# A change to a kernel

A Trainium2 kernel in Tile. Each change is traced through the code before it is run; then its result is given, and at the end why.

## The inputs

From the reference program:

~~~python
D_MODEL = 2048
BATCH = 1
SEQ = 512
DEPTH = 2
N_MIXERS = 2
N_ATTN_LAYERS = (DEPTH + 1) // 2
N_RWKV_LAYERS = DEPTH // 2
N_VRES_LAYERS = max(N_RWKV_LAYERS - 1, 0)
DA_HEAD_DIM = 128
DA_VALUE_DIM = 2 * DA_HEAD_DIM
DA_HEADS = D_MODEL // DA_VALUE_DIM
DA_WIDTH = DA_HEADS * DA_VALUE_DIM
DA_IN_COLS = 4 * DA_WIDTH
ROPE_THETA = 10000.0
Q_BLOCK = 128
RW_HEAD_DIM = 64
RW_HEADS = D_MODEL // RW_HEAD_DIM
RW_WIDTH = RW_HEADS * RW_HEAD_DIM
DECAY_RANK = max(32, int(round(1.8 * D_MODEL ** 0.5 / 32)) * 32)
ICLR_RANK = max(32, int(round(1.8 * D_MODEL ** 0.5 / 32)) * 32)
VRES_RANK = max(32, int(round(1.3 * D_MODEL ** 0.5 / 32)) * 32)
RW_IN_COLS = 4 * RW_WIDTH + DECAY_RANK + ICLR_RANK
RW_SPLITS = [RW_WIDTH, 2 * RW_WIDTH, 3 * RW_WIDTH, 4 * RW_WIDTH, 4 * RW_WIDTH + DECAY_RANK]
GN_EPS = 64e-5
NORM_EPS = 1e-6
kernel_name = "hybrid_diffattn_rwkv7_interleaved"
F32 = jnp.float32
~~~

The reference program's inputs, by name, type and shape:

~~~text
x: float32 [1, 512, 2048]
positions: int32 [1, 512]
norm_w: float32 [2, 2048]
da_w_in: float32 [1, 2048, 8192]
da_q_gain: float32 [1, 128]
da_k_gain: float32 [1, 128]
da_lam_q1: float32 [1, 128]
da_lam_k1: float32 [1, 128]
da_lam_q2: float32 [1, 128]
da_lam_k2: float32 [1, 128]
da_subln_w: float32 [1, 256]
da_w_out: float32 [1, 2048, 2048]
rw_w_in: float32 [1, 2048, 8384]
rw_mu: float32 [1, 8384]
rw_w0: float32 [1, 2048]
rw_decay_up: float32 [1, 96, 2048]
rw_a0: float32 [1, 2048]
rw_iclr_up: float32 [1, 96, 2048]
rw_k_k: float32 [1, 2048]
rw_k_a: float32 [1, 2048]
rw_r_k: float32 [1, 32, 64]
rw_gn_w: float32 [1, 2048]
rw_gn_b: float32 [1, 2048]
rw_w_out: float32 [1, 2048, 2048]
rw_vres_down: float32 [0, 2048, 64]
rw_vres_mu: float32 [0, 64]
rw_v0: float32 [0, 2048]
rw_vres_up: float32 [0, 64, 2048]
~~~

## The kernel

This version passes the check below. Parts that the changes do not touch are left out, as marked.

~~~python
import math
from contextlib import ExitStack
import numpy as np
import concourse.bacc as _bacc
import concourse.bass as bass
import concourse.tile as tile
from concourse import mybir
from concourse._compat import with_exitstack
from concourse.bass_utils import run_bass_kernel_spmd
from concourse.masks import make_identity
F32 = mybir.dt.float32
F32R = mybir.dt.float32r
# ... lines 13 to 19 left out
P = 128
D = 2048
T = 512
KT = D // P
# ... lines 24 to 30 left out
AHEAD, SCAN, SOLVE = 2000, 3000, 4000
def ahead(offset):
    def deco(f):
        def g_(g, *a, **k):
            with g.tc.high_priority(offset=offset):
# ... lines 36 to 52 left out
def load_w(g, raw, part, k0, ks, queue=None):
    w, c = part
    with g.tc.issue_after(g.last) if g.last and not queue else ExitStack():
        ld = (queue or g.nc.sync).dma_start(out=raw[:, ks.start : ks.stop], in_=w[c][:, k0 + ks.start : k0 + ks.stop])
    g.last = ld.ins if g.last and not queue else g.last
    return ld.ins
def add_w(g, raw, part, k0):
    w, c = part
    return g.nc.gpsimd.dma_start(out=raw[:], in_=w[c][:, k0 : k0 + KG], accum_op=ALU.add).ins
@urgent
def split_w(g, parts, kg, cols, k0, raw=None, fine=False, turn=None):
# ... lines 64 to 71 left out
    for ks in [slice(k, k + 1) for k in range(kg)] if fine else [slice(0, kg)]:
        k = k0 + ks.start
        with ExitStack() as after:
            for ins in g.made[-1] if turn and g.made else ():
                after.enter_context(g.tc.issue_after(ins))
            a = nc.scalar.copy(hi[:, ks], raw[:, ks])
            d = nc.vector.tensor_sub(lo[:, ks], raw[:, ks], hi[:, ks].bitcast(F32))
        if turn:
            turn(ks.stop - ks.start, a.ins, d.ins)
# ... lines 81 to 91 left out
class Chain:
# ... lines 93 to 95 left out
    def step(self, g):
        with g.tc.high_priority(offset=SCAN):
            self.wait = next(self.steps, None)
        for on, done in enumerate((g.state, g.copied)):
            if done and g.later and g.later[0][0] == on:
                with g.tc.issue_after(done.ins):
                    g.later.pop(0)[1]()
        g.state = g.copied = None
        if self.wait is None:
            g.chains.remove(self)
    def finish(self, g):
        while self.wait is not None:
            with g.tc.issue_after(g.m.ins):
                self.step(g)
def tick(g, m):
    g.m = m
    if g.chains:
        c = g.chains[0]
        c.wait -= 1
        if c.wait <= 0:
            with g.tc.issue_after(m.ins):
                c.step(g)
def unit_tok(g, aH, aL, parts, cols, npp=NT, more=None, late=True, turn=None, behind=None):
# ... lines 119 to 123 left out
    for k0 in range(0, KT, KG):
# ... lines 125 to 129 left out
        for i, (k, t) in enumerate(order):
# ... lines 131 to 134 left out
            with g.tc.issue_after(behind) if behind and not m else ExitStack():
# ... lines 136 to 192 left out
def copy_out(g, dst, ps):
    with g.tc.high_priority(offset=AHEAD):
        for d, p in zip(dst, ps):
            m = g.nc.scalar.copy(d, p[:])
    return m.ins
# ... lines 198 to 240 left out
def head_vg(g, h, vg, G):
# ... lines 242 to 252 left out
    g.gated = ta.ins, gd.ins
    return V, VL, G
def attention(g, h, qkT, qkL, sq, V, VL, G, gap, rows=None, keys=()):
# ... lines 256 to 309 left out
    def turn_y(t):
# ... lines 311 to 335 left out
        for c, (hh, hl) in enumerate(last):
            nc.scalar.activation(hh[:, ts], pv[:, c], AF.Copy, scale=g.subw[:, c : c + 1])
            g.rowsplit = nc.vector.scalar_tensor_tensor(hl[:, ts], pv[:, c], g.subw[:, c : c + 1],
                                                        hh[:, ts].bitcast(F32), ALU.mult, ALU.subtract).ins
    for i in range(NT + 3):
# ... lines 341 to 344 left out
        if i < NT + 2:
            yield 12
# ... lines 347 to 354 left out
        if i == 0 and keys:
            yield 7
            turn_qk(*keys[0])
            yield 9
            turn_qk(*keys[1], "pc")
            yield max(gap - 28, 6)
        else:
            yield gap - 12
    if rows is not None:
        rows += last
def split_row(g, yr):
# ... lines 366 to 369 left out
    g.rowsplit = nc.vector.tensor_sub(hl[:], yr, hh[:].bitcast(F32)).ins
    return hh, hl
def split_rows(g, src, tags, bufs, n=KT, late=KT, behind=()):
    out = []
    for k in range(n):
        yr = g.work.tile([P, T], F32, name="yr", tag=tags[k % len(tags)], bufs=bufs)
        g.nc.sync.dma_start(out=yr[:], in_=src[k * P : (k + 1) * P, :])
        with ExitStack() as after:
            for ins in behind if k >= late else ():
                after.enter_context(g.tc.issue_after(ins))
# ... lines 380 to 383 left out
def input_sums(g, pairs, late):
# ... lines 385 to 410 left out
    for k in range(NH4):
        (a, b), (c, d) = [(pairs[k][:, i, 0:256], pairs[k][:, i, 256:512]) for i in range(2)]
        if late:
            with g.tc.high_priority(offset=SCAN if k < 2 else 0):
# ... lines 415 to 428 left out
def take(g, acc, ps, op=ALU.add, of=None):
    with g.tc.high_priority(offset=SCAN):
        for a, p, o in zip(acc, ps, of or acc):
            g.nc.vector.tensor_tensor(out=a, in0=o, in1=p[:], op=op)
def unit_head(g, aps, h, t1s, sq, turned):
# ... lines 434 to 442 left out
    def load(i, k0, parts):
        pool, tag, bufs = (g.work, "Te", 1) if i == N - 1 else (g.wraw, "wraw", 3)
        raw = pool.tile([P, KG, 512], F32, name="wraw", tag=tag, bufs=bufs)
        g.loaded = load_w(g, raw, parts, k0 + i * KG, slice(0, KG))
        return raw
    def split(raw):
# ... lines 449 to 453 left out
    def products(out, lhs, raw, start=False, end=False):
        wt = split(raw)
# ... lines 456 to 464 left out
    def all_groups(out, lhs, raw, start=False, end=False, then=None, also=None):
        added = None
        for i in range(N):
# ... lines 468 to 472 left out
            for x, k0, n in adds:
                with g.tc.issue_after(added) if added else ExitStack():
                    added = add_w(g, x, k0[0], k0[1] + n * KG)
    def s4(out, keep, start=False, end=False):
        def raw(i):
            keep.append(load(i, NH4, c2))
            if last and i == 0:
                g.reloaded = g.loaded
# ... lines 481 to 531 left out
class Rows:
    def __init__(self, pairs, i):
        self.pairs, self.i = pairs, i
    def __getitem__(self, k):
        return self.pairs[k][self.i]
NS = 6
PLACES = {"11": (0, 0), "12": (0, 1), "21": (1, 0), "22": (1, 1)}
def sum_forms(g, src, i, rows, homes):
    nc = g.nc
    for r, k0 in zip(rows, (i * KG, NS + i * KG)):
        if isinstance(src, list):
            for k in range(KG):
                with g.tc.issue_after(g.rowsplit):
                    nc.vector.tensor_add(r[:, k], *(x[:].bitcast(F32) for x in src[k0 + k]))
        else:
            with g.tc.issue_after(g.begun):
# ... lines 548 to 550 left out
    for nm, o, x, y, op in (("S1", d, b, d, ALU.subtract), ("S3", b, a, b, ALU.subtract),
                            ("S2", d, d, a, ALU.subtract), ("S4", c, c, d, ALU.add)):
        with g.tc.issue_after(g.rowsplit):
# ... lines 554 to 569 left out
def seven(g, w, load, rows, sums, c1, c2, acc, Ts, banks, done, begin=None):
# ... lines 571 to 592 left out
    def take(nm, ps, op=ALU.add):
        with g.tc.high_priority(offset=SCAN):
# ... lines 595 to 655 left out
def layer0(g, aps):
    nc, tc = g.nc, g.tc
    lx = ExitStack()
    g.lc = lx.enter_context(tc.tile_pool(name="lc0", bufs=1))
    with ExitStack() as cx:
        g.work = cx.enter_context(tc.tile_pool(name="work", bufs=2))
        t1_tile = lambda: g.work.tile([P, 512], F32, name="t1", tag="t1", bufs=4)
        pairs = [g.work.tile([P, 2, T], F32, name="pair", tag=tag, bufs=1)
                 for tag in ("acc1", "G", "V", "VL", "Ta", "Tb", "Tc", "Td")]
        xT = [p[:, i] for i in range(2) for p in pairs]
        ss = g.const.tile([P, NT], F32, name="ss0")
        def load_x(k, n):
            for k in range(k, k + n):
                with tc.issue_after(g.last) if g.last else ExitStack():
                    g.last = nc.sync.dma_start(out=xT[k], in_=aps["xT"][:, k]).ins
# ... lines 671 to 673 left out
        def warm_up(n, m=None):
            for _ in range(n):
                with tc.issue_after(m) if m else ExitStack():
                    m = nc.tensor.matmul(warm[:, :P], g.ident[:], g.ident[:], start=True, stop=True).ins
            return m
        with tc.high_priority(offset=AHEAD):
            g.first += [(g.wraw.tile([P, 2, 512], F32, name="wraw", tag="wraw"), i == 0) for i in range(3)]
            g.prm_a = g.const.tile([P, 32], F32, name="norms")
            first = nc.scalar.dma_start(out=xT[0], in_=aps["xT"][:, 0]).ins
            with tc.issue_after(first):
                first = nc.scalar.dma_start(out=g.prm_a[:], in_=aps["norm_w"]).ins
# ... lines 685 to 688 left out
            with tc.issue_after(first):
# ... lines 690 to 699 left out
        def turn(n, a, d):
            for k in range(len(g.hH), len(g.hH) + n):
                with tc.high_priority(offset=AHEAD), tc.issue_after(a), tc.issue_after(d):
# ... lines 703 to 708 left out
        for cb, tags in enumerate((("qkL",), ("sA2",), ("sC2",), ("qkL",))):
            n = NT // len(tags)
            xs = []
            for i, tag in enumerate(tags):
                xr = g.work.tile([P, n, 512], F32, name=f"x{cb}", tag=tag, bufs=1)
                with tc.issue_after(g.made[(7, 10, 15, 15)[cb]][0]):
# ... lines 715 to 717 left out
            for t in range(NT):
                junk = g.work.tile([P, 512], F32, name="junkx", tag="al", bufs=1)
                with tc.issue_after(g.made[12 + t][0] if cb == 0 else copied):
                    nc.scalar.activation(junk[:], xs[t], AF.Square, accum_out=sc[:, t, cb : cb + 1])
        nc.vector.reduce_sum(ss[:], sc[:], AX.X)
        nc.vector.tensor_scalar(ss[:], ss[:], 1.0 / D, EPS, ALU.mult, ALU.add)
# ... lines 724 to 729 left out
        masked = nc.gpsimd.affine_select(out=g.mask[:], in_=g.mask[:], compare_op=ALU.is_ge, fill=NEG,
                                base=(NT - 1) * P, pattern=[[-1, T]], channel_multiplier=1).ins
        with tc.issue_after(g.made[9][0]), tc.issue_after(g.made[9][1]):
            with tc.issue_after(masked):
                rope_tables(g, aps)
        with tc.issue_after(copied), tc.issue_after(g.made[-1][1]), tc.issue_after(masked):
# ... lines 736 to 738 left out
        with tc.issue_after(g.made[9][1]):
            nc.vector.tensor_scalar(g.subw[:], g.subw[:], 0.5 * (1.0 - LAMBDA_INIT), None, ALU.mult)
        before = None
        for h in range(NH):
# ... lines 743 to 747 left out
            def keys(n, t1s=t1s, qkT=qkT):
                for t in range(n):
                    turn_qk(g, t1s, *qkT, t)
                    if t < n - 1:
                        yield 20
# ... lines 753 to 755 left out
            else:
# ... lines 757 to 759 left out
                input_sums(g, pairs, False)
# ... lines 761 to 767 left out
                input_sums(g, pairs, True)
# ... lines 769 to 775 left out
        for k in range(KT - 2):
            rows.append([g.hp.tile([P, T], F32R, name=n, tag=n) for n in ("hH", "hL")])
            for x, d in zip(rows[k], g.ys):
                with tc.issue_after(g.reloaded):
                    loaded = nc.sync.dma_start(out=x[:].bitcast(F32), in_=d[k * P : (k + 1) * P, :]).ins
# ... lines 781 to 787 left out
        def new_x(cb):
            xq = g.work.tile([P, NT, 512], F32, name="xq", tag=("sA", "sB", "qkL", "qkT")[cb], bufs=1)
            with tc.issue_after(loaded):
# ... lines 791 to 794 left out
        def store_x(cb, t):
            xr = xs[cb][:, t, :]
            junk = g.work.tile([P, 512], F32, name="junkx", tag="a", bufs=1)
            with tc.high_priority(offset=SCAN if cb > 1 else 0):
# ... lines 799 to 836 left out
        def normalise(half):
            with tc.high_priority(offset=SOLVE if half.start else 0):
                nc.vector.reduce_sum(ss[:, half], g.ssx[:, half], AX.X)
                nc.vector.tensor_scalar(ss[:, half], ss[:, half], 1.0 / D, EPS, ALU.mult, ALU.add)
# ... lines 841 to 844 left out
        def more_h(n, m):
            for k in range(len(g.hH), min(n, KT)):
                xq, c0 = xs[k // 4], k % 4 * P
                ps = g.ps.tile([P, 512], F32, name="xT", tag="pa", bufs=2)
                for t in range(NT):
                    if c0 == 0 and t >= 2:
                        scale(k // 4, t)
                    with tc.issue_after(m.ins) if m else ExitStack():
                        nc.tensor.transpose(ps[:, t * P : (t + 1) * P], xq[:, t, c0 : c0 + P], g.ident[:])
                with tc.high_priority(offset=AHEAD):
                    make_h(g, ps[:], KT + k)
        def half_h(k, half, m, bank=(g.ps, "pa", 2)):
            ps = bank[0].tile([P, 512], F32, name="xT", tag=bank[1], bufs=bank[2])
            for i in range(2):
                xq, c0 = xs[(k + i) // 4], (k + i) % 4 * P
                for t in range(2):
# ... lines 861 to 863 left out
                    with tc.issue_after(m.ins) if m else ExitStack():
                        nc.tensor.transpose(ps[:, at : at + P], xq[:, tt, c0 : c0 + P], g.ident[:])
            for i in range(2):
                with tc.high_priority(offset=AHEAD if half else SOLVE):
# ... lines 868 to 908 left out
def make_h(g, ps, col, k=None, half=None):
# ... lines 910 to 918 left out
    return m.ins, d.ins
# ... lines 920 to 951 left out
C = 64
NC_ = T // C
HALF = 32
# ... lines 955 to 958 left out
def rwkv_consts(g, aps):
# ... lines 960 to 963 left out
    with g.tc.issue_after(g.made[-1][0]):
        for t, n in ((pb, "rw_cols"), (g.mu, "rw_mu_cols"), (g.mut, "rw_mu_lora")):
            nc.scalar.dma_start(out=t[:], in_=aps[n])
    yield 10
    g.omu = c.tile([P, 64], F32, name="omu")
    g.omut = c.tile([RK, 2], F32, name="omut")
    with g.tc.issue_after(g.gated[1]):
# ... lines 971 to 983 left out
        nc.vector.tensor_copy(o[C:], g.prm[second][C:])
        g.prm[nm] = o
    yield 8
def rwkv_masks(g):
    nc, c = g.nc, g.lc
    g.rmask = c.tile([P, NC_, C], BF16, name="rmask")
    nc.gpsimd.memset(g.rmask[:], 1.0)
    nc.gpsimd.memset(g.rmask[:, :, 0:1], 0.0)
    g.TT = [c.tile([P, NC_, 2, C], F32, name=f"TT{i}") for i in range(2)]
    for TT in g.TT:
        nc.gpsimd.memset(TT[:], 0.0)
    g.hdec = c.tile([P, 1], F32, name="hdec")
    nc.gpsimd.memset(g.hdec[:], -0.5 * DECAY)
    bones = g.work.tile([P, P], F32, name="bones", tag="X", bufs=1)
    nc.gpsimd.memset(bones[:], 0.0)
    nc.gpsimd.memset(bones[0:C, 0:C], 1.0)
    nc.gpsimd.memset(bones[C:P, C:P], 1.0)
    g.ones = c.tile([P, P], F32R, name="ones")
    nc.vector.tensor_copy(g.ones[:], bones[:])
LAG = 2
class Pair:
    pass
def mus(g, i, j):
    n = i * 16 + j
    return g.mu[:, n : n + 1], g.omu[:, n : n + 1]
def sum_channels(g, out, ones, x):
    h, l = x
    g.nc.tensor.matmul(out, ones, h[:], start=True, stop=False)
    g.nc.tensor.matmul(out, ones, l[:], start=False, stop=True)
def stage1(g, j, k, up):
    nc, w = g.nc, g.work
    p = Pair()
    col = lambda n: g.prm[n][:, j : j + 1]
    ch = lambda ap: ap.rearrange("p (c t) -> p c t", c=NC_)
    th = []
    for i, nm in enumerate(("hw0", "ha0")):
        (uH, uL), (xH, xL) = up, g.dwda[i]
        ps = g.ps.tile([P, 512], F32, name="pt", tag="pb", bufs=2)
        mm3(nc, ps[:], uH[:, i, :], uL[:, i, :], xH[:], xL[:], True, True)
        o = w.tile([P, T], F32, name=f"th{i}", tag=f"th{i}", bufs=1)
        nc.scalar.activation(o[:], ps[:], AF.Tanh, bias=col(nm), scale=0.5)
        th.append(o)
    lw, tha = th
    nc.scalar.activation(lw[:], lw[:], AF.Identity, bias=g.hdec[:], scale=-0.5 * DECAY)
    l = w.tile([P, NC_, C], F32, name="l", tag="l", bufs=1)
    m = g.small.tile([P, NC_], F32, name="m", tag="m", bufs=3)
    p.E = w.tile([P, NC_, C + 1], F32, name="E", tag="E", bufs=1)
    p.gam = g.small.tile([P, NC_], F32, name="gam", tag="gam", bufs=3)
    p.AR = w.tile([P, NC_, 2, C], F32, name="AR", tag="AR", bufs=3)
    p.BK = w.tile([P, NC_, 2, C], F32, name="BK", tag="BK", bufs=1)
    p.f = w.tile([P, T], F32, name="f", tag="f", bufs=1)
    def decays():
        nc.vector.tensor_tensor_scan(l[:].rearrange("p c t -> p (c t)"), g.rmask[:].rearrange("p c t -> p (c t)"),
                                     lw[:], 0.0, ALU.mult, ALU.add)
        nc.vector.tensor_scalar(m[:], l[:, :, C - 1], 0.5, None, ALU.mult)
        nc.vector.tensor_sub(l[:], l[:], m[:, :, None].to_broadcast([P, NC_, C]))
    def exponentials():
        nc.scalar.activation(p.E[:, :, 0], m[:], AF.Exp, scale=-1.0)
        nc.scalar.activation(p.E[:, :, 1:], l[:], AF.Exp)
        nc.scalar.activation(l[:], l[:], AF.Exp, scale=-1.0)
        nc.scalar.activation(p.f[:], tha[:], AF.Identity, bias=col("omka"), scale=col("hka"))
    def queries():
        nc.vector.tensor_mul(p.f[:], p.f[:], k[:])
        nc.vector.scalar_tensor_tensor(p.AR[:, :, 0, :], ch(k[:]), col("nkk"), p.E[:, :, 0:C], ALU.mult, ALU.mult)
        nc.vector.tensor_mul(l[:], ch(k[:]), l[:])
    def scales():
        for i in range(2):
            nc.scalar.activation(p.BK[:, :, i, :], ch(tha[:]), AF.Identity, bias=col(f"bk_b{i}"),
                                 scale=col(f"bk_s{i}"))
    def keys():
        nc.vector.tensor_mul(p.BK[:], p.BK[:], l[:, :, None, :].to_broadcast([P, NC_, 2, C]))
        p.k2 = w.tile([P, T], F32, name="k2", tag="k2", bufs=1)
        nc.scalar.activation(p.k2[:], k[:], AF.Square, scale=col("kk"))
        nc.vector.tensor_add(p.gam[:, 0 : NC_ - 1], m[:, 0 : NC_ - 1], m[:, 1:NC_])
        nc.scalar.activation(p.gam[:, 0 : NC_ - 1], p.gam[:, 0 : NC_ - 1], AF.Exp)
    g.later += [(0, decays), (1, exponentials), (0, queries), (1, scales), (1, keys)]
    return p
def stage2(g, j, r, p):
    nc = g.nc
    while g.later:
# ... lines 1064 to 1072 stand in the diff
    for t in range(NT):
        nc.tensor.matmul(ps[t * 32 : t * 32 + 32, :P], g.ones[:, C - 16 : C + 16].bitcast(F32),
                         p.k2[:, t * P : (t + 1) * P], start=True, stop=True, tile_position=(0, t * 32))
    ss = w.tile([P, P], F32, name="ssl", tag="ssl", bufs=1)
    with g.tc.high_priority(offset=SOLVE):
        nc.scalar.copy(ss[:], ps[:, :P])
        for h in range(2):
            nc.sync.dma_start(
                out=g.ltd[j % 2, :, h, :, HALF, :].rearrange("b (q c) t -> q c b t", q=NT),
                in_=ss[16 * h : P : 32, :].rearrange("q (c b t) -> q c b t", c=2, b=2))
    p.G = w.tile([P, NC_, 2, 2, C], F32, name="G1", tag="G1", bufs=2)
    p.BKT = w.tile([P, NC_, P], F32, name="BKT", tag="BKT", bufs=2)
    halves = []
    for c0, tag in ((0, "pb"), (4, "pc")):
        gp = [g.ps.tile([P, 512], F32, name="gp", tag=tag, bufs=2) for _ in range(2)]
        halves.append((c0, gp))
        for i in range(4):
            for h, r_ in ((0, slice(0, C)), (1, slice(C, P))):
                m = nc.tensor.matmul(gp[h][:, i * P : (i + 1) * P], BK[r_, c0 + i, :, :], p.AR[r_, c0 + i, :, :],
                                     start=True, stop=True)
    if before:
        with g.tc.issue_after(m.ins):
            before.step(g)
    for c0, gp in halves:
        for h in range(2):
            nc.scalar.copy(p.G[:, c0 : c0 + 4, :, h, :], gp[h][:].rearrange("p (u x t) -> p u x t", u=4, x=2))
    with g.tc.high_priority(offset=SOLVE if j == D // P - 1 else 0):
        for half in range(2):
            for h in range(2):
                q0 = h * C + half * HALF
                nc.sync.dma_start(
                    out=g.ltd[j % 2, half, h, :, 0:HALF].rearrange("c s t -> s c t"),
                    in_=p.G[q0 : q0 + HALF, :, 0, h, half * HALF : (half + 1) * HALF])
def mask_gram(g, p, h):
    nc = g.nc
    for r_ in [slice(h * C, h * C + C)]:
        nc.gpsimd.affine_select(out=p.G[r_, :, 0, 1 - h, :], in_=p.G[r_, :, 0, 1 - h, :], compare_op=ALU.is_ge,
                                fill=0.0, base=-1, pattern=[[0, NC_], [1, C]], channel_multiplier=-1)
        nc.gpsimd.affine_select(out=p.G[r_, :, 1], in_=p.G[r_, :, 1], compare_op=ALU.is_ge, fill=0.0, base=0,
                                pattern=[[0, NC_], [0, 2], [1, C]], channel_multiplier=-1)
def turn_keys(g, p, c0):
    nc = g.nc
    ps = g.ps.tile([P, 512], F32, name="pt", tag="pb", bufs=2)
    for i in range(4):
        nc.tensor.transpose(ps[:, i * P : (i + 1) * P], p.BK[:, c0 + i].rearrange("p s t -> p (s t)"), g.ident[:])
    nc.scalar.copy(p.BKT[:, c0 : c0 + 4], ps[:].rearrange("p (c k) -> p c k", c=4))
@ahead(SOLVE)
def t_solve(g, j, p, split):
    nc, w = g.nc, g.work
    NQ = HALF // NG
    LT = w.tile([P, HALF + 1, HALF], F32, name="LT", tag="LT", bufs=1)
    Tm = w.tile([P, NQ, HALF], F32, name="Tm", tag="Tm", bufs=1)
    tmp = w.tile([P, NQ * HALF], F32, name="tmpl", tag="tmpl", bufs=1)
    for i in range(NG):
        ld = nc.gpsimd.dma_start(out=LT[i * 32 : i * 32 + 32], in_=g.ltd[j % 2].rearrange("b h c s t -> (b h c) s t"))
    n2 = LT[:, HALF, :]
    nc.vector.tensor_scalar(n2, n2, 1e-24, None, ALU.max)
    nc.vector.reciprocal(n2, n2)
    nc.gpsimd.memset(Tm[:], 0.0)
    tf = Tm[:].rearrange("p q t -> p (q t)")
    for i in range(NG):
        nc.gpsimd.memset(tf[i * 32 : i * 32 + 32, i :: HALF + NG], 1.0)
    def steps(a, b):
        for i in range(a, b):
            n, s = HALF - 1 - i, i // NG + 1
            tt = tmp[:, : n * s].rearrange("p (a b) -> p a b", a=s)
            nc.vector.scalar_tensor_tensor(tt, LT[:, i : i + 1, i + 1 :].to_broadcast([P, s, n]), n2[:, i : i + 1],
# ... lines 1140 to 1153 stand in the diff
GAP_D, GAP_X, GAP_T = 18, 10, 8
PARTS = 0, 21, 29, HALF - 1
def t_combine(g, j, p, lead):
    nc, w, TT = g.nc, g.work, g.TT[j % 2]
    for h in range(2):
        for half in range(2):
            o, l0 = half * HALF, half * 16 + h * NC_
            g.blocks = nc.sync.dma_start(
                out=TT[h * C + o : h * C + o + HALF, :, h, o : o + HALF],
                in_=g.td[j % 2].rearrange("q (g l) t -> (q g) l t", g=NG)[:, l0 : l0 + NC_, :]).ins
    T1 = w.tile([P, NC_, HALF], F32, name="T1", tag="T1", bufs=1)
    X = w.tile([P, NC_, HALF], F32, name="X", tag="X", bufs=1)
    px = g.ps.tile([P, 512], F32, name="px", tag="pd", bufs=1)
    yield lead
    for h in range(2):
        r_ = slice(h * C, h * C + C)
        with g.tc.issue_after(g.centred) if g.centred else ExitStack():
            nc.vector.transpose(T1[r_], TT[r_, :, h, 0:HALF])
    yield GAP_T
    N = NC_ * HALF
    blocks = [(h, h * C, slice(h * C, h * C + HALF), slice(h * C + HALF, h * C + C)) for h in range(2)]
    for c in range(NC_):
        for h, b0, lo, hi in blocks:
            nc.tensor.matmul(px[hi, c * HALF : (c + 1) * HALF], p.G[lo, c, 0, h, HALF:C], T1[lo, c, :],
                             start=True, stop=True, tile_position=(b0, b0 + HALF))
    for _, _, _, hi in blocks:
        g.lower = nc.scalar.copy(X[hi], px[hi, :N].rearrange("p (c s) -> p c s", c=NC_)).ins
    for h, b0, _, _ in blocks:
        r_ = slice(b0, b0 + C)
        copy = nc.gpsimd.tensor_copy if LAG < j < D // P - 1 else nc.scalar.copy
        copy(p.G[r_, :, 0, h, :], p.AR[r_, :, 0, :])
    yield GAP_X
    for c in range(NC_):
        for h, b0, lo, hi in blocks:
            nc.tensor.matmul(px[lo, N + c * HALF : N + (c + 1) * HALF], X[hi, c, :], TT[hi, c, h, HALF:C],
                             start=True, stop=True, tile_position=(b0 + HALF, b0))
    for h, b0, lo, _ in blocks:
        nc.scalar.copy(TT[lo, :, h, HALF:C], px[lo, N:].rearrange("p (c s) -> p c s", c=NC_))
    yield GAP_T
def stage_v(g, j, p, vps):
    nc, w = g.nc, g.work
    col = lambda n: g.prm[n][:, j : j + 1]
    ps = g.ps.tile([P, 512], F32, name="pt", tag="pd", bufs=1)
    sum_channels(g, ps[:], g.ones[:], p.rfs)
    v = shift_mix(g, vps, P, *mus(g, 2, j), "v", 1)
    p.y = w.tile([P, T], F32, name="y", tag="y", bufs=4)
    with g.tc.high_priority(offset=2 * SOLVE if 0 < j <= LAG else 0):
        nc.vector.tensor_mul(p.y[:], ps[:], v[:])
    nc.scalar.activation(p.y[:], p.y[:], AF.Identity, bias=col("hgb"))
    p.v = v
def turn_values(g, p):
    nc, w, v = g.nc, g.work, p.v
    p.VS = w.tile([P, NC_, 2, C], F32, name="VS", tag="VS", bufs=2)
    ps = g.ps.tile([P, 512], F32, name="pt", tag="pd", bufs=1)
    for t in range(NT):
        nc.tensor.transpose(ps[:, t * P : (t + 1) * P], v[:, t * P : (t + 1) * P], g.ident[:])
    pv = ps[:].rearrange("p (t h n) -> p t h n", t=NT, h=2)
    for h in range(2):
        for par in range(2):
            nc.scalar.copy(p.VS[(1 - h) * C : (2 - h) * C, par : NC_ : 2, h, :], pv[par * C : par * C + C, :, h, :])
def gate(g, j, gps, tag="v", later=None):
    nc, w = g.nc, g.work
    gt = shift_mix(g, gps, P, *mus(g, 3, j), tag, 1)
    th = w.tile([P, T], F32, name="thg", tag="thg", bufs=1)
    nc.scalar.activation(th[:], gt[:], AF.Tanh, scale=0.5)
    def weighted():
        with g.tc.issue_after(g.solved) if later else ExitStack():
            nc.vector.scalar_tensor_tensor(gt[:], th[:], 1.0, gt[:], ALU.add, ALU.mult)
        return gt
    return weighted if later else weighted()
def gated(g, j, p, gt, last=False):
    g.nc.vector.tensor_mul(gt[:], gt[:], p.y[:])
    if last:
        return
    g.nc.gpsimd.dma_start(out=g.yd2[j * P : (j + 1) * P, :], in_=gt[:])
HEADS = ((0, slice(0, C)), (1, slice(C, P)))
def chain(g, j, p, delay, gap, gap_s, others=(), lead=GAP_D - GAP_T):
    def steps():
        yield from t_combine(g, j, p, lead)
        yield from scan_pair(g, j, p, gap, gap_s, dict(others))
    p.chain = Chain(g, steps(), delay)
    return p.chain
def scan_pair(g, j, p, gap, gap_s, others):
    nc, w, VS = g.nc, g.work, p.VS
    both = lambda ap: ap.rearrange("p h n -> p (h n)")
    p.SA = w.tile([P, NC_ - 1, C], F32, name="SA", tag="SA", bufs=1)
    for h, r_ in HEADS:
        g.begun = nc.gpsimd.memset(VS[r_, 0, h, :], 0.0).ins
    for c in range(NC_):
# ... lines 1243 to 1250 left out
        if 0 < c < NC_ - 1:
            Sg = w.tile([P, C], F32, name="Sg", tag="Sg", bufs=2)
            nc.gpsimd.tensor_scalar(Sg[:], p.SA[:, c - 1, :], p.gam[:, c : c + 1], None, ALU.mult)
        yield gap
# ... lines 1255 to 1257 left out
        yield gap
        if c == NC_ - 1:
# ... lines 1260 to 1262 left out
        for h, r_ in HEADS:
            s_ = sm[r_, o + h * C : o + h * C + C]
            if c:
                g.state = nc.vector.scalar_tensor_tensor(VS[r_, c + 1, h, :], s_, p.gam[r_, c : c + 1], Sg[r_, :],
                                                         ALU.mult, ALU.add)
            else:
                nc.vector.tensor_scalar(VS[r_, c + 1, h, :], s_, p.gam[r_, c : c + 1], None, ALU.mult)
        if c in others:
            others[c]()
        yield gap_s
    outputs(g, j, p)
    centre(g, p)
def outputs(g, j, p):
    nc = g.nc
    p.Y = [g.ps.tile([P, 512], F32, name="Y", tag="pc", bufs=2) for _ in range(2)]
    place = lambda h, c: p.Y[h][c % 2 * C : c % 2 * C + C, c // 2 * C : c // 2 * C + C]
    for c in range(NC_):
        for h, _ in HEADS:
            nc.tensor.matmul(place(h, c), p.G[:, c, 1, h, :], p.VS[:, c, h, :], start=c < 2, stop=c == 0,
                             skip_group_check=True)
    for c in range(1, NC_):
        for h, r_ in HEADS:
            nc.tensor.matmul(place(h, c), p.AR[r_, c, 1, :], p.SA[r_, c - 1, :], start=False, stop=True,
                             skip_group_check=True)
def centre(g, p):
    nc, w, Y = g.nc, g.work, p.Y
    s1 = g.small.tile([P, NT, 2], F32, name="s1", tag="s1", bufs=3)
    p.yc = w.tile([P, 2 * NT, C], F32, name="yc", tag="yc", bufs=1)
    for h in range(2):
        yg = Y[h][:, : NT * C].rearrange("p (t n) -> p t n", t=NT)
        nc.vector.reduce_sum(s1[:, :, h], yg, AX.X)
        nc.vector.tensor_scalar(s1[:, :, h], s1[:, :, h], 1.0 / C, None, ALU.mult)
        c = nc.vector.tensor_sub(p.yc[:, h::2, :], yg, s1[:, :, h : h + 1].to_broadcast([P, NT, C]))
    g.centred = c.ins
def group_norm(g, j, p):
    p.chain.finish(g)
    nc, w, yc = g.nc, g.work, p.yc
    NG = 2 * NT
    sq = w.tile([P, NG, C], F32, name="ysq", tag="ysq", bufs=1)
    nc.scalar.activation(sq[:], yc[:], AF.Square)
    var = g.small.tile([P, NG], F32, name="var", tag="var", bufs=3)
    nc.vector.reduce_sum(var[:], sq[:], AX.X)
    nc.vector.tensor_scalar(var[:], var[:], 1.0 / C, GN_EPS, ALU.mult, ALU.add)
    rs = g.small.tile([P, NG], F32, name="rsg", tag="rsg", bufs=3)
    rsqrt(g, rs[:], var[:], NG, "r8")
    nc.vector.tensor_mul(yc[:], yc[:], rs[:, :, None].to_broadcast([P, NG, C]))
def finish_y(g, j, p, bank=("pd", 1)):
    nc, yc = g.nc, p.yc
    ps = g.ps.tile([P, 512], F32, name="pt", tag=bank[0], bufs=bank[1])
    for t in range(NT):
        nc.tensor.transpose(ps[:, t * P : (t + 1) * P], yc[:, 2 * t : 2 * t + 2, :].rearrange("p h n -> p (h n)"),
                            g.ident[:])
    nc.vector.scalar_tensor_tensor(p.y[:], ps[:], g.prm["hgw"][:, j : j + 1], p.y[:], ALU.mult, ALU.add)
def layer1(g, aps):
    nc, tc = g.nc, g.tc
    with ExitStack() as cx:
        g.lc = cx.enter_context(tc.tile_pool(name="lc1", bufs=1))
        g.work = cx.enter_context(tc.tile_pool(name="work1", bufs=2))
        rwkv_masks(g)
        w = g.work
        pairs = []
        def proj(i, j, **k):
            return unit_chan(g, (aps["rw_w_in"], i * KT + j), P, **k)[0]
        def begin(j):
            c0 = j * P
            u = g.wraw.tile([RK, 2, P], F32, name="upw", tag="wraw")
            nc.sync.dma_start(out=u[:, 0, :], in_=aps["rw_decay_up"][0, :, c0 : c0 + P])
            nc.sync.dma_start(out=u[:, 1, :], in_=aps["rw_iclr_up"][0, :, c0 : c0 + P])
            up = split_act(g, u[:], w, "up")
            pairs.append(stage1(g, j, shift_mix(g, proj(1, j), P, *mus(g, 1, j), "k", 1), up))
        def receptances(j):
            ps = proj(0, j)
            with tc.high_priority(offset=2 * SOLVE if 0 < j <= LAG else 0):
                return shift_mix(g, ps, P, *mus(g, 0, j), "r", 1)
        def gate_of(i, tag="v", **k):
            return gate(g, i, proj(3, i, **k), tag)
        weights = []
        def weigh():
            for i, weighted in weights:
                gated(g, i, pairs[i], weighted())
            weights.clear()
        begin(0)
        r = receptances(0)
        for j in range(D // P):
            p = pairs[j]
            if j:
                others = [(0, lambda p=p: turn_keys(g, p, 0)), (1, lambda p=p: turn_keys(g, p, 4)),
                          (2, lambda p=p: turn_values(g, p))]
                if j > LAG + 1:
                    others[0] = (0, lambda p=p, i=j - 2: (turn_keys(g, p, 0), finish_y(g, i, pairs[i])))
                elif j > 1:
                    others.append((3, lambda i=j - 2: finish_y(g, i, pairs[i])))
                full = LAG < j < D // P - 1
                if full:
                    others += [(4, lambda p=p: next(p.solve)), (6, lambda p=p: (next(p.solve), weigh()))]
# ... lines 1358 to 1364 stand in the diff
            def behind(m, j=j, p=p, normed=normed):
                if j > 1:
                    pairs[j - 2].chain.finish(g)
                with tc.issue_after(m.ins):
                    gram(g, j, p, j > LAG + 1 and pairs[j - 1].chain)
# ... lines 1370 to 1376 stand in the diff
                    group_norm(g, j - 2, pairs[j - 2])
            stage_v(g, j, p, proj(2, j, behind=(18, behind)))
            if j == 0:
                turn_keys(g, p, 0)
                turn_keys(g, p, 4)
                turn_values(g, p)
            if j == 1:
                first = gate_of(0, "g0")
            if j + 1 < D // P:
                begin(j + 1)
            if j > LAG:
                weights.append((j - LAG, gate(g, j - LAG, proj(3, j - LAG), later=True)))
            if j + 1 < D // P:
                r = receptances(j + 1)
            weigh()
            if j == LAG:
                gated(g, 0, pairs[0], first)
        chain(g, j, p, 24, 5, 5, lead=24)
        gps = proj(3, j - 1)
        group_norm(g, j - 1, pairs[j - 1])
        gts = [gate(g, j - 1, gps)]
        def last_but_one(m):
            with tc.issue_after(m.ins):
                finish_y(g, j - 1, pairs[j - 1], ("pc", 2))
                gated(g, j - 1, pairs[j - 1], gts[0], True)
        gts.append(gate(g, j, proj(3, j, behind=(15, last_but_one)), "E"))
        rows = split_rows(g, g.yd2, ("r", "k", "th0", "th1", "l", "f", "xH", "xL"), 1, j - 1)
        def all_rows(n, _):
            if n >= 4 and len(rows) == KT - 2:
                rows.append(split_row(g, gts[0][:]))
            if n >= KT - 2 and len(rows) == KT - 1:
                group_norm(g, j, p)
                finish_y(g, j, p)
                gated(g, j, p, gts[1], True)
                rows.append(split_row(g, gts[1][:]))
        sums = []
        one = lambda *tags: [(w, t, {"BKT": 2, "VS": 2, "y": 4}.get(t, 1)) for t in tags]
        homes = ({"S1": one("BKT"), "S2": one("BKT"), "S4": one("l", "f"), "S3": one("y", "y")},
                 {"S1": one("VS"), "S2": one("VS"), "S4": one("xH", "xL"), "S3": one("y", "y")},
                 {"S1": one("th0", "th1"), "S2": one("r", "k"), "S4": one("E", "thg"), "S3": one("yc", "v")})
        def all_sums(n, _):
            if n >= 4 * len(sums) + 2 and len(sums) < NS // KG:
                if sums:
                    both = w.tile([P, 2, KG, 512], F32, name="frow", tag="G1", bufs=2)
                    frow = [both[:, i] for i in range(2)]
                else:
                    frow = [w.tile([P, KG, 512], F32, name="frow", tag=t, bufs=1)[:] for t in ("LT", "BK")]
                sums.append(sum_forms(g, g.yd2, len(sums), frow, homes))
        yH, yL = Rows(rows, 0), Rows(rows, 1)
        for cb in range(2):
            cs = slice(cb * 512, (cb + 1) * 512)
            pts = unit_tok(g, yH, yL, (aps["rw_w_out"], cb), 512, 2, more=(all_rows, all_sums)[cb],
                           late=cb == 0)
            for t in range(NT):
                if not cb:
                    xr = w.tile([P, 512], F32, name="xr1", tag=("r", "k", "th0", "th1")[t], bufs=1)
                elif t % 2 == 0:
                    xr = wide = w.tile([P, 2, 512], F32, name="xr1", tag="AR", bufs=3)
                xr = wide[:, t % 2, :] if cb else xr
                with tc.issue_after(g.blocks):
                    nc.sync.dma_start(out=xr[:], in_=g.xd[t * P : (t + 1) * P, cs])
                nc.vector.tensor_add(xr[:], xr[:], pts[t][:])
                nc.scalar.dma_start(out=aps["out"][t * P : (t + 1) * P, cs], in_=xr[:])
        acc = {}
        for nm in ("11", "21", "22", "12"):
            t, c = PLACES[nm]
            a = w.tile([P, 2, 512], F32, name="acc", tag="AR", bufs=3)
            nc.sync.dma_start(out=a[:], in_=g.xd[t * 256 : t * 256 + 256, 1024 + c * 512 : 1536 + c * 512].rearrange(
                "(t p) c -> p t c", p=P))
            acc[nm] = [a[:, i, :] for i in range(2)]
        def done(nm):
            t, c = PLACES[nm]
            for i, a in enumerate(acc[nm]):
                r0 = (2 * t + i) * P
                nc.scalar.dma_start(out=aps["out"][r0 : r0 + P, 1024 + c * 512 : 1536 + c * 512], in_=a)
        def banks(i):
            if i == 0:
                return [g.pp.tile([P, 512], F32, name="pp", tag="pp") for _ in range(2)]
            return [g.ps.tile([P, 512], F32, name="pt", tag=("pb", "pc")[i - 1], bufs=2) for _ in range(2)]
        Ts = [flat(x) for x in g.TT] + [w.tile([P, KG, 512], F32, name="T2", tag="BK", bufs=1)]
# ... lines 1457 to 1460 left out
def body(ctx, tc, nc, aps):
# ... lines 1462 to 1464 left out
    g.chains, g.later, g.state, g.copied = [], [], None, None
# ... lines 1466 to 1472 left out
    g.ys = [dr.tile([D - 256, T], F32, name=f"ys{i}") for i in range(2)]
    g.yd2 = dr.tile([D, T], F32, name="yd2")
    g.xd = aps["x1"] if "x1" in aps else dr.tile([T, D], F32, name="xd")
    g.ltd = dr.tile([2, 2, 2, NC_, HALF + 1, HALF], F32, name="ltd")
    g.td = dr.tile([2, HALF // NG, P, HALF], F32, name="td")
# ... lines 1478 to 1490 left out
def kernel(**inputs):
# ... lines 1492 to 1500 left out
    given["rw_mu_cols"], given["rw_mu_lora"] = columns(mu[: 4 * D]), columns(mu[4 * D :], RK)
    given["da_w_in"] = blocks(given["da_w_in"][0].reshape(D, 2, 2, NH, 256).transpose(0, 3, 1, 2, 4).reshape(D, -1), 512)
    given["rw_w_lora"] = blocks(given["rw_w_in"][0, :, 4 * D :], 2 * RK)
    given["rw_w_in"] = blocks(given["rw_w_in"][0, :, : 4 * D], P)
# ... lines 1505 to 1509 left out
    aps["out"] = nc.dram_tensor("out_0_dram", (T, D), F32, kind="ExternalOutput").ap()
# ... lines 1511 to 1513 left out
    return r.results[0]["out_0_dram"].reshape(1, T, D)
~~~

## The check

Each version is built for the chip and then run in the instruction-level simulator with its race detector on. The run must end, and the outputs must be finite and agree with the reference within bounds. A version can fail by a data race, a semaphore race, a deadlock, NaN or inf, wrong values, a read of memory that it has not written, or a refusal by the build. The simulator fills memory that was never written with NaN and refuses most reads of bytes that still belong to an earlier tile. Tile gives a tile its slot at its first write; tiles of one tag take their slots in the order in which the code first writes them, while other ready work may be reordered; a deadlock over slots is found when the kernel is built.

## Change 1, to the kernel above

~~~diff
--- before.py
+++ after.py
@@ -1064,9 +1064,10 @@
         g.later.pop(0)[1]()
     col = lambda n: g.prm[n][:, j : j + 1]
     with g.tc.high_priority(offset=2 * SOLVE if 0 < j <= LAG else 0):
-        nc.vector.tensor_mul(p.AR[:, :, 1, :], r[:].rearrange("p (c t) -> p c t", c=NC_), p.E[:, :, 1:])
+        scaled = nc.vector.tensor_mul(p.AR[:, :, 1, :], r[:].rearrange("p (c t) -> p c t", c=NC_), p.E[:, :, 1:])
     nc.vector.scalar_tensor_tensor(r[:], r[:], col("hrk"), p.f[:], ALU.mult, ALU.mult)
     p.rf = r
+    return scaled
 def gram(g, j, p, before):
     nc, w, BK = g.nc, g.work, p.BK
     ps = g.ps.tile([P, 512], F32, name="pt", tag="pa", bufs=1)
@@ -1140,14 +1141,13 @@
                                            Tm[:, 0:s, i : i + 1].to_broadcast([P, s, n]), ALU.mult, ALU.mult)
             nc.vector.tensor_add(Tm[:, 0:s, i + 1 :], Tm[:, 0:s, i + 1 :], tt)
     def parts():
-        for a, b in zip(PARTS, PARTS[1:]):
-            with g.tc.high_priority(offset=SOLVE), g.tc.issue_after(g.state.ins) if a and split else ExitStack():
+        for a, b in zip(split, split[1:]):
+            with g.tc.high_priority(offset=SOLVE), g.tc.issue_after(g.state.ins) if a else ExitStack():
                 steps(a, b)
                 if b == HALF - 1:
                     g.solved = nc.vector.tensor_mul(Tm[:], Tm[:], n2[:, None, :].to_broadcast([P, NQ, HALF])).ins
                     nc.sync.dma_start(out=g.td[j % 2].rearrange("q l t -> l q t"), in_=Tm[:])
-            if split:
-                yield
+            yield
     p.solve = parts()
     next(p.solve, None)
     return ld.ins
@@ -1358,7 +1358,11 @@
                 gaps = ((6, 8) if j > LAG + 1 else (5, 6)) if full else (4, 4) if j > LAG else (4, 5)
                 leads = {1: 64, LAG: 18, LAG + 1: 42}
                 chain(g, j - 1, pairs[j - 1], 5, *gaps, others, leads.get(j, GAP_D - GAP_T)).step(g)
-            stage2(g, j, r, p)
+            scaled = stage2(g, j, r, p)
+            if j == 1:
+                g.state = scaled
+                next(pairs[0].solve)
+                g.state = None
             normed = j > LAG + 1 and pairs[j - 2].chain.wait is None
             if normed:
                 group_norm(g, j - 2, pairs[j - 2])
@@ -1370,7 +1374,7 @@
                 with tc.issue_after(g.lower) if normed else ExitStack():
                     p.rfs = split_act(g, p.rf[:], w, "x")
                 mask_gram(g, p, 0)
-                loaded = t_solve(g, j, p, LAG < j < D // P - 1)
+                loaded = t_solve(g, j, p, (0, 19, HALF - 1) if j == 0 else PARTS if LAG < j < D // P - 1 else (0, HALF - 1))
                 with tc.issue_after(loaded):
                     mask_gram(g, p, 1)
                 if j > 1 and not normed:
~~~

### Trace

1. Hunks in order.
 a. `stage2`: the `tensor_mul` into `p.AR[:, :, 1, :]` gets the name `scaled`, and it is returned. Tiles AR (bufs 3), E (bufs 1) and r are touched as before.
 b. `parts()` in `t_solve`: boundaries come from `split` instead of `PARTS`. The `issue_after(g.state.ins)` applies when `a` is nonzero, and the `yield` is now unconditional. Tiles LT, Tm, tmpl (bufs 1 each) and DRAM `g.td[j % 2]`.
 c. `layer1` loop: after `stage2`, at `j == 1`, `g.state = scaled`, `next(pairs[0].solve)`, `g.state = None`.
 d. The `t_solve` call: `(0, 19, 31)` for j = 0, `PARTS` for j = 3..14, `(0, 31)` for j = 1, 2, 15.

2. The returned value. `nc.vector.tensor_mul` yields an object that has `.ins`, as in `g.solved = nc.vector.tensor_mul(...).ins`. `g.state` is read as `g.state.ins` in `parts`, so assigning the object and not its `.ins` is right. At j = 0 the return value is simply dropped. The operands of the multiplication do not change.

3. Generator trips, j = 2 (one part). `zip((0, 31), (31,))` gives (0, 31). Then `a` = 0, so the context is `ExitStack()`. `steps(0, 31)` runs, `b == HALF - 1` holds, `g.solved` is set and the `td[0]` DMA is written. The generator then stops at `yield`. Nobody resumes it at j = 2, and no work follows the yield, so nothing is lost. The same holds for j = 1 and j = 15.

4. Generator trips, j = 5 (full). `PARTS` = 0, 21, 29, 31 gives (0, 21), (21, 29), (29, 31). The first is taken by `next(p.solve, None)` in `t_solve`. The other two are taken by `others` entries 4 and 6. The call at entry 6 reaches b = 31 and writes `td[1]`. These belong to `p=p`, that is pair 5, while the chain being stepped in that trip is pair 4's. In trip j = 6 pair 5's chain begins, and by then all three parts have been traced. This closes as before the change.

5. Generator trips, j = 0. The parts are (0, 19) and (19, 31). `t_solve` takes only (0, 19). The test `b == HALF - 1` is 19 == 31, false, so neither the scaling of Tm by n2 nor the store `nc.sync.dma_start(out=g.td[j % 2]..., in_=Tm[:])` is made in trip 0. Both wait for the new `next(pairs[0].solve)` in trip 1. Question: does anything read `g.td[0]` before that call?

6. Trip j = 1, statement by statement. `if j:` holds. `others` gets three entries, `full` = `LAG < 1 < 15` = False, and `gaps` = (4, 5). Then comes, inside `if j:`, `chain(g, j - 1, pairs[j - 1], 5, *gaps, others, leads.get(j, ...)).step(g)`. That is pair 0's chain, and it is stepped at once. `step` does `self.wait = next(self.steps, None)`, which enters `steps()` and then `t_combine(g, 0, p, 64)`.

7. `t_combine` before its first yield. For h in 0, 1 and half in 0, 1 it traces `nc.sync.dma_start(out=TT[...], in_=g.td[j % 2].rearrange("q (g l) t -> (q g) l t", g=NG)[:, l0 : l0 + NC_, :])`. With j = 0 these are four loads of `g.td[0]`, with l0 = 0, 16, 8, 24. `yield lead` stands only after them. A lead of 64 therefore delays the transposes but not the loads.

8. After `.step(g)` returns come `scaled = stage2(g, 1, r, p)` and then `next(pairs[0].solve)`. So the four loads of `td[0]` are traced before the only store of pair 0's solution. Could Tile place the store first? Tile takes dependencies from the access history in traced order. A load traced before the store is no reader of that store. The later store receives a write-after-read edge behind the loads. Priorities and `issue_after` cannot turn that edge round.

9. Earlier contents of `g.td`. It is `dr.tile([2, HALF // NG, P, HALF], F32, name="td")`. The printed writer is the store in `parts`, indexed `j % 2`. Before pair 0's second part no printed store has run: pair 1's `t_solve` comes in `behind`, under `stage_v` of trip 1, later still, and goes to `td[1]`. No printed line fills `td[0]` beforehand. The four loads thus read DRAM that was never written.

10. Consequence beyond the load. The blocks land in `TT`, the T1 transposes and the px matmuls take them, and any NaN there would spread into the scan. That comes after the loads themselves, so the read is met first.

11. The ordering at the new call. `issue_after(scaled.ins)` holds the VectorE steps (19..30) behind the AR multiplication. That multiplication needs pair 1's `E` and r, and neither depends on Tm or `td`. No cycle appears. `g.state = None` afterwards restores what `step` had already left: `g.state = g.copied = None`.

12. Slots. LT, Tm and tmpl have one buffer each. Pair 0's second part still uses them when trip 1 runs `next(pairs[0].solve)`. Pair 1's `t_solve` asks for the next tiles only later, in `stage_v(... behind=(18, behind))`. Last access precedes next first write, so no slot deadlock is seen. Shapes at i = 19..30 are the same as in the unsplit loop, and the numeric result of the split solve is unchanged.

13. The reader of `g.solved`. `weighted` is used from j > LAG on, by which time the name has been set by several solves. It closes.

14. Weighing. The helper changes, the generator and the slots all hold. The fault is the place of the resumption: the chain of pair 0 loads `td[0]` in its first step, ahead of `next(pairs[0].solve)` in traced order. It is certain on every schedule, since dependencies follow that order. A run that let the unwritten bytes through would show NaN later, but the read of memory never written comes first. The forecast is a failure at the `t_combine` loads of `td[0]`.

Verdict before the run: it reads memory that it has not written, or goes out of bounds (chance of passing: 3 in 100).

### Result

The version produced NaN or inf.

~~~text
NonfiniteError: td_80 has 8192 nan elements, 100%
~~~

## Trying a fix

Steps 7 to 9 found it. The 8192 NaN elements of `td_80`, 100%, equal one `t_combine` load: 32 rows times `NC_` 8 times 32. Pair 0's first chain step must be traced after the resumed solve, which must stay behind `scaled`; so the patch moves that step.

~~~diff
--- before.py
+++ after.py
@@ -1358,5 +1358,7 @@
                 gaps = ((6, 8) if j > LAG + 1 else (5, 6)) if full else (4, 4) if j > LAG else (4, 5)
                 leads = {1: 64, LAG: 18, LAG + 1: 42}
-                chain(g, j - 1, pairs[j - 1], 5, *gaps, others, leads.get(j, GAP_D - GAP_T)).step(g)
+                chain(g, j - 1, pairs[j - 1], 5, *gaps, others, leads.get(j, GAP_D - GAP_T))
+                if j > 1:
+                    pairs[j - 1].chain.step(g)
             scaled = stage2(g, j, r, p)
             if j == 1:
@@ -1364,4 +1366,5 @@
                 next(pairs[0].solve)
                 g.state = None
+                pairs[0].chain.step(g)
             normed = j > LAG + 1 and pairs[j - 2].chain.wait is None
             if normed:
~~~

The store of `td[0]` is now traced before pair 0's four loads, so each load waits for it. No `tick` is printed between the chain's creation and its first step, and `stage2` has emptied `g.later`, so the step releases nothing else. Slots, shapes and other trips stay the same. The remaining risk is an ordering in left-out lines, or a slot deadlock from the later loads; both look unlikely. Chance of passing: 88 in 100.

The patched version passed the check.

The pass confirms that tracing the store of `td[0]` before pair 0's four loads is enough in the simulator; the patched version was not run on a chip. It cures the fault and keeps the split `(0, 19, HALF - 1)` and the resumption behind `scaled`. What it gives up is the early step of pair 0's chain, which is now traced after `stage2` of trip 1. The two hunks passed together, so neither is proven alone.

## Why change 1 failed

The rule comes from Tile: dependencies follow the traced order, and priority or `issue_after` cannot reverse them. A load traced before the store that fills its buffer never waits for that store.

In the passing kernel `split` was false for pair 0, so no `yield` interrupted `parts` and trip 0 made the store.

A chip would be harmed, by the code: `TT` would be filled from whatever DRAM held instead of the solution. This was not run.

The trace in hindsight. The forecast named the right cause, loads of `g.td[0]` that precede its store. Steps 5 to 9 decided it, above all step 8 on traced order.

Step 14 and the verdict err on the form of the report. Step 14 says a run "would show NaN later", and the verdict names an unwritten read where the result was NaN or inf. The message puts the NaN on `td_80` itself, so the unwritten bytes were reported as NaN where they were read.

The pass of the patched version leaves the slot and cycle checks of steps 11 and 12 without a counterexample in the simulator. No second fault showed.

To carry over. When work that ends in a store is split across a generator, check that the resumption which makes the store is traced before every load that is meant to read what it stores, including loads a consumer generator traces before its first `yield`.
